# A change to a kernel

A Trainium2 kernel in raw Bass. Each change is traced through the code before it is run; then its result is given, and at the end why.

## The inputs

From the reference program:

~~~python
D_MODEL = 1024
BATCH = 1
SEQ = 512
DEPTH = 2
D_FF = 2816
MLSTM_HEADS = 4
MLSTM_HEAD_DIM = 64
MLSTM_WIDTH = MLSTM_HEADS * MLSTM_HEAD_DIM
MLSTM_CHUNK = 64
SSM_HEADS = 8
SSM_HEAD_DIM = 64
SSM_WIDTH = SSM_HEADS * SSM_HEAD_DIM
SSM_STATE = 128
SSM_GROUPS = 2
SSM_CONV = 4
SSM_CONV_DIM = SSM_WIDTH + 2 * SSM_GROUPS * SSM_STATE
SSM_CHUNK = 128
DIFF_HEADS = 4
DIFF_QK_DIM = 32
DIFF_V_DIM = 64
DIFF_WIDTH = DIFF_HEADS * DIFF_V_DIM
Q_BLOCK = 128
REL_BUCKETS = 32
REL_MAX_DIST = 128
D_MIX = MLSTM_WIDTH + SSM_WIDTH + DIFF_WIDTH
IN_SPLIT_SIZES = (MLSTM_WIDTH, MLSTM_WIDTH, MLSTM_WIDTH, MLSTM_WIDTH, MLSTM_HEADS, MLSTM_HEADS,
                  SSM_WIDTH, SSM_CONV_DIM, SSM_HEADS,
                  2 * DIFF_HEADS * DIFF_QK_DIM, 2 * DIFF_HEADS * DIFF_QK_DIM, DIFF_WIDTH)
D_IN = sum(IN_SPLIT_SIZES)
NORM_EPS = 1e-6
DEPTH_2 = 1
GRID_W = 64
CTX_LEN = 256
MIX_WIDTH = D_MODEL
DN_WIDTH = MIX_WIDTH // 2
DN_HEADS = 4
DN_HEAD_DIM = DN_WIDTH // DN_HEADS
def setup_inputs(seed=0):
    out = dict(first_inputs(seed))
    for name, value in second_inputs(seed + 1).items():
        if name != "x":
            out[name + "_2"] = value
    return out
def setup_inputs(seed=0):
    import zlib
    import numpy as np
    out = dict(_drawn_inputs(seed))
    spreads = {}
    factors = {'ssm_conv_b': 5.277,
     'ctx_2': 6.973,
     'c_ctx_2': 8.0,
     'b_mod_2': 8.0,
     'norm1_2': 8.0,
     'norm2_2': 8.0,
     'a_log_2': 3.73,
     'dn_norm_2': 8.0,
     'pool_scale_2': 4.297,
     'norm_f_2': 2.827}
    for name, (base, spread) in spreads.items():
        noise = np.random.default_rng([zlib.crc32(name.encode()), seed]).standard_normal(out[name].shape)
        drawn = base * np.exp(spread * noise) if base else spread * noise
        out[name] = __import__('jax').numpy.asarray(drawn.astype(out[name].dtype))
    for name, factor in factors.items():
        out[name] = (out[name] * factor).astype(out[name].dtype)
    return out
~~~

## The kernel

This version passes the check below. Parts that the changes do not touch are left out, as marked.

~~~python
import numpy as np
import concourse.bass as bass
import concourse.mybir as mybir
from concourse.alu_op_type import AluOpType as ALU
F32 = mybir.dt.float32
FR = mybir.dt.float32r
U32 = mybir.dt.uint32
ACT = mybir.ActivationFunctionType
AX = mybir.AxisListType.X
T = 512
D = 1024
FF = 2816
NF = FF // 128
BIG = 1.0e30
MEM_AT = 16512
# ... lines 16 to 29 stand in the diff
    for h in range(4):
        sel[h, h] = 1.0
    rel = 511 - np.arange(640)
    n = np.maximum(rel, 0)
    nf = np.maximum(n, 1).astype(np.float32)
    large = 16 + (np.log(nf / np.float32(16)) / np.float32(np.log(8.0)) * np.float32(16)).astype(np.int32)
    bucket = np.where(n < 16, n, np.minimum(large, 31))
    oh = ((bucket[None, :] == np.arange(32)[:, None]) & (rel >= 0)[None, :]).astype(np.float32)
    neg = np.tile(np.where(rel < 0, np.float32(-BIG), np.float32(0.0)), (128, 1))
    box = np.zeros((4, 512, 512), np.float32)
    for g, w in enumerate((2, 4, 8, 16)):
# ... lines 41 to 45 left out
        R = ((np.arange(8)[None] >= lr[:, None]) & (np.arange(8)[None] < hr[:, None])) * 1.0
        C = ((np.arange(64)[None] >= lc[:, None]) & (np.arange(64)[None] < hc[:, None])) * 1.0
        cnt = ((hr - lr)[:, None] * (hc - lc)[None, :]).astype(np.float64).reshape(512)
        K = np.kron(R, C) / cnt[:, None] - np.eye(512)
        box[g] = K.T
# ... lines 51 to 59 left out
    out, at = {}, 0
# ... lines 61 to 67 left out
    def tick(self, key, by=1):
        self.n += by
        assert self.value.setdefault(key, self.n) == self.n, key
        return self.sem, by
    def at(self, key):
        return self.sem, (self.value.get(key, 1) if self.k.counting else self.value[key])
# ... lines 74 to 76 left out
    def tick(self, key, by=1):
        return self.count.tick((self.name, key), by)
    def at(self, key):
        return self.count.at((self.name, key))
# ... lines 81 to 83 left out
    def wait_ge(self, *points):
        for sem, v in points:
            if self.seen.get(sem.name, 0) < v:
                self.seen[sem.name] = v
                self.h.wait_ge(sem, v)
# ... lines 89 to 92 left out
    def __init__(self, k, name, slots, before=None):
        self.slots, self.count, self.released = slots, 0, {}
        self.landed = [k.count(f"{name}{i}") for i in range(len(slots))]
        self.before = before or {}
# ... lines 97 to 108 left out
    def at(self, n):
        return self.landed[n % len(self.slots)].at(n)
    def slot(self, n, w=SLOT):
        return self.slots[n % len(self.slots)][:, 0:w]
def mm(e, out, l, r, start=True, stop=True):
    return e.h.matmul(out, l, r, start=start, stop=stop)
# ... lines 115 to 118 left out
def tt(e, out, a, b, op):
    return e.h.tensor_tensor(out, a, b, op)
def ts(e, out, a, s1, op0, s2=None, op1=None):
    if op1 is None:
        return e.h.tensor_scalar(out, a, s1, None, op0)
    return e.h.tensor_scalar(out, a, s1, s2, op0, op1)
def stt(e, out, a, s, b, op0, op1):
    return e.h.scalar_tensor_tensor(out, a, s, b, op0, op1)
def act(e, out, a, f, bias=0.0, scale=1.0, acc=None):
    if acc is not None:
        return e.h.activation(out, a, f, bias=bias, scale=scale, accum_out=acc)
    return e.h.activation(out, a, f, bias=bias, scale=scale)
# ... lines 131 to 144 left out
class Kernel:
    def __init__(self, nc, A, out_x):
        self.nc, self.A, self.out_x, self.counting = nc, A, out_x, True
        self.counts, self.top, self.where, self.nbuf, self.unit_log = {}, 0, {}, 0, []
        self.NM = 53000
        self.memu = nc.alloc_sbuf_tensor_at("memu", [128, 192], U32, offset=MEM_AT + 4 * self.NM)
        self.bank = [nc.alloc_psum_tensor(f"ps{i}", [128, 512], F32) for i in range(8)]
        al = self.al
        self.ring = Ring(self, "w_landed", [al(SLOT) for _ in range(NSLOT)])
        self.kst = al(128 * len(CONSTS))
        self.K = {n: self.kst[:, i * 128:(i + 1) * 128] for i, n in enumerate(CONSTS)}
        self.CO = {n: i * 128 for i, n in enumerate(CONSTS)}
# ... lines 157 to 165 left out
        self.b4f = al(2048)
        self.bias4 = v3(self.b4f, 4)
# ... lines 168 to 170 left out
        self.two = [al(512), al(512)]
# ... lines 172 to 177 left out
        self.hd = nc.dram_tensor("h_scratch", [T, D], F32)
# ... lines 179 to 185 left out
    def at(self, a, n, dt=F32):
        h = self.nc.alloc_sbuf_tensor_at(f"b{self.nbuf}", [128, n], dt, offset=MEM_AT + 4 * a)
        self.nbuf += 1
        self.where[h.name] = a
        return h[:, :]
    def al(self, n):
        a = self.top
        self.top += (n + 7) // 8 * 8
        assert self.top <= self.NM, (self.top, self.NM)
        return self.at(a, n)
    def reset(self, to=None):
        self.top = self.base if to is None else to
    def fr(self, ap):
        return self.at(self.where[ap.tensor.name] + ap.offset, ap.shape[1], FR)
    def parts(self, hi, lo, n=512):
        h, l = v3(self.fr(hi), 8), v3(self.fr(lo), 8)
        return lambda k: (h[:, k, 0:n], l[:, k, 0:n])
    def col(self, n, i=0, w=1):
        return self.cols[:, self.coff[n][0] + i:self.coff[n][0] + i + w]
    def row(self, n):
        return self.rows[:, self.roff[n][0]:self.roff[n][0] + self.roff[n][1]]
# ... lines 207 to 212 stand in the diff
        self.P, self.S, self.V, self.G = (Part(k.count(f"{kind}_{n}"), name) for n in ("sums", "acts", "vecs", "pools"))
        self.ends = []
    def enter(self, e):
        for c, key in self.before.ends:
            e.wait_ge(c.at(key))
# ... lines 218 to 222 left out
    def __init__(self, kind, n, half, src, tag, nf=8):
        self.kind, self.n, self.half, self.src, self.tag, self.nf = kind, n, half, src, tag, nf
class Dense(Stage):
    after, presplit = None, False
# ... lines 227 to 230 left out
    def add(self, kind, src, w, tag, nf=8):
        n = self.k.ring.reserve(1)
        for half in range(2):
# ... lines 234 to 238 left out
    def ahead(self, i):
# ... lines 240 to 242 left out
        elif self.after is not None:
# ... lines 244 to 266 left out
    def split_act(self, e, i):
        hi, lo, src = self.views(i)
# ... lines 269 to 272 left out
        e.h.copy(hi, src).then_inc(*self.S.tick(("hi", i)))
    def split_dve(self, e, i):
        hi, lo, src = self.views(i)
        e.wait_ge(self.S.at(("hi", i)))
        tt(e, lo, src, hi.bitcast(F32), ALU.subtract).then_inc(*self.V.tick(("lo", i)))
        if self.items[i].half:
            self.k.ring.released[self.items[i].n] = [(self.V, ("lo", i))]
    def fm_pe(self, e, i, bank, n, src, ready, order=range(8)):
        hi, lo, _ = self.views(i)
        e.wait_ge(self.V.at(("lo", i)))
# ... lines 283 to 286 left out
    def tok_pe(self, e, i, bank, src, ready):
        half = self.items[i].half
        w = [self.views(j) for j in (i - half, i - half + 1)]
        e.wait_ge(self.V.at(("lo", i - half + 1)))
        for t in (2 * half, 2 * half + 1):
            c = slice(t * 128, t * 128 + 128)
            for k in range(8):
                hi, lo, _ = w[k // 4]
# ... lines 295 to 312 left out
    def norm_pe(self, e, bank, n, there):
        e.wait_ge(there)
        mm(e, bank[:, 0:n], self.k.K["one"], self.k.nacc[:, 0:n]).then_inc(*self.P.tick("norm"))
    def norm_dve(self, e, bank, n):
        r = self.k.rstd[:, 0:n]
        e.wait_ge(self.P.at("norm"))
        ts(e, r, bank[:, 0:n], 1.0 / D, ALU.mult, EPS, ALU.add).then_inc(*self.V.tick("mean"))
# ... lines 320 to 323 left out
    def scale_act(self, e, n, dst, full=None):
# ... lines 325 to 327 left out
        for k in range(8):
            e.wait_ge(self.V.at(("scaled", k)))
            e.h.copy(dst(k)[0], self.norm_tmp(k, n, full)).then_inc(*self.S.tick(("nhi", k)))
# ... lines 331 to 349 left out
    def small_pe(self, e, bank, w, n, src):
        hi, lo = (v3(x[:, 128 * w:128 * w + 128], 8) for x in (self.k.swh, self.k.swl))
# ... lines 352 to 363 left out
    def small_tr_dve(self, e, bank, nt, dst):
        e.wait_ge(self.P.at("small_tr"))
        e.h.tensor_copy(dst, v3(bank[:, 0:16 * nt], nt)).then_inc(*self.V.tick("small_tr"))
class Modulation(Stage):
# ... lines 368 to 376 left out
        self.ends = [(self.S, ("fm", 7)), (self.V, "Ac"), (self.P, ("fm", 7))]
# ... lines 378 to 419 left out
    def evict(self, e, odd):
        k = self.k
        C = self.S if odd else self.V
# ... lines 423 to 431 left out
    def act(self, e):
        k, A, nc = self.k, self.k.A, self.k.nc
        e.h.dma_start(k.cols, A["cols"]).then_inc(*self.dma["cols"].tick(0, 16))
        e.h.dma_start(k.kst, A["k_const"]).then_inc(*self.dma["k_const"].tick(0, 16))
        e.h.dma_start(k.sel[0:4, :], A["k_sel"]).then_inc(*self.dma["k_sel"].tick(0, 16))
        e.h.dma_start(k.rows, A["rows"]).then_inc(*self.dma["rows"].tick(0, 16))
        e.h.dma_start(self.smw, A["smallw"]).then_inc(*self.dma["smallw"].tick(0, 16))
        e.wait_ge(self.dma["cols"].at(0))
        act(e, self.tmp, k.col("c", 0, 16), ACT.Tanh, scale=0.5).then_inc(*self.S.tick("tanh"))
        self.consts(e)
        e.h.dma_start(self.xt0, A["x"].rearrange("(t p) d -> p t d", p=128)).then_inc(*self.dma["x"].tick(0, 16))
        e.h.copy(k.swh, self.smw).then_inc(*self.S.tick("swh"))
        self.evict(e, 1)
        yield
    def dve(self, e):
        k = self.k
        e.wait_ge(self.S.at("tanh"))
        ts(e, self.tmp, self.tmp, 0.5, ALU.mult, 0.5, ALU.add).then_inc(*self.V.tick("sig"))
# ... lines 450 to 459 left out
        for dst, at, c, n in ((k.A1, 8, 0, "norm1"), (k.A2, 32, 0, "norm2"), (k.Ac, 8, 1, "norm1")):
# ... lines 461 to 466 left out
class Conv(Dense):
    def conv_init(self, raw, n, tmp, tile0, dst, scale):
        self.raw, self.cn, self.ctmp, self.tile0, self.dst, self.scale = raw, n, tmp, tile0, dst, scale
    def put_act(self, e, i, bank, there):
        nr = self.raw.shape[1]
        e.wait_ge(there, self.V.at("zero"))
        if i >= nr:
            e.wait_ge(self.V.at(("conv", i - nr, 3)))
        e.h.copy(self.raw[:, i % nr, 2:self.cn + 2], bank[:, 0:self.cn]).then_inc(*self.S.tick(("raw", i)))
    def conv_dve(self, e, i):
# ... lines 477 to 480 left out
        ts(e, x, r[:, 0:n], k.cols[:, w:w + 1], ALU.mult).then_inc(*self.V.tick(("conv", i, 0)))
# ... lines 482 to 486 left out
        ts(e, y, y, 0.5, ALU.mult, 0.5, ALU.add).then_inc(*self.V.tick(("csig", i)))
        e.wait_ge(self.V.at(("csig", i)))
        tt(e, self.dst(i), x, y, ALU.mult).then_inc(*self.V.tick(("silu", i)))
    def conv_act(self, e, i):
# ... lines 491 to 493 left out
        if self.scale(i) is not None:
            e.wait_ge(self.V.at(("silu", i)))
            act(e, x, self.dst(i), ACT.Square).then_inc(*self.S.tick(("csq", i)))
    def finish_pe(self, e, i, bank):
        e.wait_ge(self.S.at(("csq", i)))
        mm(e, bank[:, 0:self.cn], self.k.K["one"], self.ctmp[i % 2]).then_inc(*self.P.tick(("csum", i)))
    def finish_dve(self, e, i, bank):
        y = self.ctmp[2 + i % 2]
        e.wait_ge(self.P.at(("csum", i)))
        ts(e, y, bank[:, 0:self.cn], EPS, ALU.add).then_inc(*self.V.tick(("cmean", i)))
# ... lines 504 to 512 left out
    def conv_done(self, i):
        return self.V.at(("silu", i) if self.scale(i) is None else ("cfin", i))
class Delta(Stage):
    def __init__(self, k, name, nt, kT, Kt, Vt, qT, ab, O, inputs, al=None):
        super().__init__(k, "delta", name)
        al = al or k.al
        self.nt, self.kT, self.Kt, self.Vt, self.qT, self.ab, self.O, self.inputs = nt, kT, Kt, Vt, qT, ab, O, inputs
        w8 = lambda: v3(al(8 * nt), nt)
        self.a, self.beta, self.x, self.e_, self.u, self.d = (w8() for _ in range(6))
# ... lines 522 to 537 stand in the diff
        return m[:, self.tile(step, j), j:j + 1]
    def cs(self, step, j):
        return slice(self.tile(step, j) * 128, self.tile(step, j) * 128 + 128)
    def half(self, j):
        return (0, 64) if j < 4 else (64, 0)
# ... lines 543 to 548 stand in the diff
            for dr in range(2):
                c = slice(8 * i + 4 * dr, 8 * i + 4 * dr + 4)
                xs = self.x[:, i, 4 * dr:4 * dr + 4]
                mm(e, B[0][:, c], K["LE" if dr == 0 else "GE"], xs)
                mm(e, B[0][:, n8 + c.start:n8 + c.stop], K["GT" if dr == 0 else "LT"], xs)
        mm(e, B[0][:, 2 * n8:3 * n8], K["one"], self.x.rearrange("p a b -> p (a b)")).then_inc(*P.tick("cum"))
        yield
        for s in range(nt):
            for j in J:
                lam = K["LE"] if j < 4 else K["GE"]
                e.wait_ge(V.at((s, j, "XB")))
                if s:
# ... lines 561 to 568 stand in the diff
                e.wait_ge(S.at((s, j, "Ex")))
                p = mm(e, B[j][:, 0:128], kh, kh)
                if self.qT is not None:
                    p = mm(e, B[j][:, 128:256], kh, self.qT[:, j % 4, self.cs(s, j)])
# ... lines 573 to 612 stand in the diff
                if s:
                    e.wait_ge(V.at((s - 1, j, "state")))
                mm(e, B[j][:, 0:128], self.wT[j], k.ctxS[:, j, :]).then_inc(*P.tick((s, j, "wS")))
            yield
            for j in J:
                e.wait_ge(V.at((s, j, "new")))
                p = mm(e, B[j][:, 0:128], self.kt[j], self.uu[j])
                if self.qT is not None:
                    mm(e, B[j][:, 128:256], self.qT[:, j % 4, self.cs(s, j)], k.ctxS[:, j, :])
                    p = mm(e, B[j][:, 256:384], self.W[j], self.uu[j])
                p.then_inc(*P.tick((s, j, "state")))
            yield
    def act(self, e):
        k, P, S, V, G = self.k, self.P, self.S, self.V, self.G
        nt, n8, B = self.nt, 8 * self.nt, k.bank
        self.enter(e)
        e.wait_ge(V.at(("a", nt - 1)))
        act(e, self.d, self.a, ACT.Abs).then_inc(*S.tick("abs"))
        e.wait_ge(S.at("abs"))
        act(e, self.e_, self.d, ACT.Exp, scale=-1.0).then_inc(*S.tick("exp"))
# ... lines 633 to 635 left out
        act(e, self.d[:, 0, :], k.row("al2"), ACT.Exp).then_inc(*S.tick("al"))
# ... lines 637 to 639 left out
        act(e, self.e_, self.e_, ACT.Exp, scale=-1.0).then_inc(*S.tick("bexp"))
        e.wait_ge(V.at("bmin"))
        act(e, self.beta, self.beta, ACT.Exp).then_inc(*S.tick("bnum"))
        e.wait_ge(P.at("cum"))
        act(e, self.eg, v3(B[0][:, 0:n8], nt), ACT.Exp).then_inc(*S.tick("eg"))
        act(e, self.tail, v3(B[0][:, n8:2 * n8], nt), ACT.Exp).then_inc(*S.tick("tail"))
        act(e, self.etot, v3(B[0][:, 2 * n8:3 * n8], nt), ACT.Exp).then_inc(*S.tick("etot"))
        yield
# ... lines 648 to 654 stand in the diff
                if s == 0 and j == 0:
                    e.wait_ge(V.at("bg"))
                if s:
                    e.wait_ge(P.at((s - 1, j, "state")))
                act(e, self.kbg[j], kt_, ACT.Copy, scale=self.sc(self.bg, s, j))
                act(e, self.kt[j], kt_, ACT.Copy, scale=self.sc(self.tail, s, j)).then_inc(*S.tick((s, j, "kt")))
# ... lines 661 to 679 stand in the diff
                e.wait_ge(P.at((s, j, "wu")))
                e.h.copy(self.wT[j], B[j][:, 0:128]).then_inc(*S.tick((s, j, "wT")))
# ... lines 682 to 687 stand in the diff
        self.enter(e)
        for c, key in self.inputs:
            e.wait_ge(c.at(key))
        for i in range(nt):
            tt(e, self.a[:, i, :], self.ab[:, i, 0:8], k.row("dtb2"), ALU.add).then_inc(*V.tick(("a", i)))
        e.wait_ge(S.at("exp"))
        ts(e, self.u, self.e_, 1.0, ALU.add).then_inc(*V.tick("u"))
        e.wait_ge(V.at("u"))
        ts(e, self.d, self.u, -1.0, ALU.add).then_inc(*V.tick("d"))
# ... lines 697 to 702 left out
        e.wait_ge(V.at("soft"), S.at("al"))
        for i in range(nt):
            stt(e, self.x[:, i, :], self.x[:, i, :], -1.0, self.d[:, 0, :], ALU.mult, ALU.mult).then_inc(*V.tick(("x", i)))
        e.wait_ge(S.at("bexp"))
        ts(e, self.e_, self.e_, 1.0, ALU.add).then_inc(*V.tick("bden"))
# ... lines 708 to 713 stand in the diff
        ts(e, self.nb, self.beta, -1.0, ALU.mult).then_inc(*V.tick("nb"))
        e.wait_ge(S.at("eg"))
# ... lines 716 to 724 stand in the diff
                e.wait_ge(P.at((s, j, "kk")), G.at((s, j, "mask")))
                if j == 0 and s == 0:
                    e.wait_ge(V.at("nb"))
                stt(e, self.P_[j], B[j][:, 0:128], self.sc(self.nb, s, j), self.Ex[j][:, 0:128], ALU.mult,
                    ALU.mult).then_inc(*V.tick((s, j, "P")))
                if self.qT is not None:
                    tt(e, self.W[j], B[j][:, 128:256], self.Ex[j][:, 128:256], ALU.mult).then_inc(*V.tick((s, j, "W")))
                ts(e, self.vb[j], vt_, self.sc(self.beta, s, j), ALU.mult).then_inc(*V.tick((s, j, "vb")))
# ... lines 733 to 752 stand in the diff
            for j in self.J:
                e.wait_ge(P.at((s, j, "wu")), S.at((s, j, "wT")))
                e.h.tensor_copy(self.uu[j], B[j][:, 128:256]).then_inc(*V.tick((s, j, "uu")))
            yield
# ... lines 757 to 762 stand in the diff
                st = k.ctxS[:, j, :]
                stt(e, st, st, self.sc(self.etot, s, j), B[j][:, 0:128], ALU.mult, ALU.add).then_inc(
                    *V.tick((s, j, "state")))
                if self.qT is not None:
                    o = self.O[:, self.tile(s, j), (j % 4) * 128:(j % 4) * 128 + 128]
                    stt(e, o, B[j][:, 128:256], self.sc(self.eg, s, j), o, ALU.mult, ALU.add).then_inc(
                        *V.tick((s, j, "o1")))
                    e.wait_ge(V.at((s, j, "o1")))
                    tt(e, o, B[j][:, 256:384], o, ALU.add).then_inc(*V.tick((s, j, "out")))
            yield
# ... lines 773 to 790 stand in the diff
        super().__init__(k, "ctx", "ctx")
        al = k.al
        k.reset()
        self.kT = v3(al(4 * 256), 4)
# ... lines 795 to 802 left out
        self.conv_init(v3(al(8 * 260), 8), 256, [al(256) for _ in range(4)], 4,
                       lambda i: self.kT[:, i, :] if i < 4 else self.vT[:, i - 4, :], lambda i: 1.0 if i < 4 else None)
        self.items, self.nt = [], 2
        for blk in range(4):
            self.add("fm", k.A["win2"][2 + blk], SLOT, (blk,))
        self.number()
        self.dma = k.count("in_ctx")
        self.ends = [(self.V, "S0"), (self.S, ("turn", 3)), (self.P, ("turn", 3))]
# ... lines 811 to 822 left out
    def pe(self, e):
        k, P, S, V = self.k, self.P, self.S, self.V
        self.enter(e)
        e.wait_ge(self.dma.at(0))
        for c in range(8):
            if c == 7:
                e.wait_ge(self.fm_there(0))
            for t in range(2):
                p = k.tr(e, k.bank[c % 7][:, t * 128:t * 128 + 128], self.ct[:, t, c * 128:c * 128 + 128])
# ... lines 832 to 843 left out
        for m in range(4):
            src, _ = self.turn(m)
# ... lines 846 to 850 left out
    def act(self, e):
        k, P, S, V = self.k, self.P, self.S, self.V
        self.enter(e)
        e.h.dma_start(self.ct, k.A["ctx"].rearrange("(t p) d -> p t d", p=128)).then_inc(*self.dma.tick(0, 16))
        for c in range(8):
            if c % 2:
                e.wait_ge(P.at(("fm", c)))
                e.h.copy(self.cT[:, c, :], k.bank[c % 7][:, 0:256]).then_inc(*S.tick(("fm", c)))
            self.stat_act(e, c, self.cT[:, c, :], self.fm_there(c))
        self.scale_act(e, 256, self.hp)
        self.split_act(e, 0)
        self.split_act(e, 1)
        for i in range(8):
            if i + 2 < 8:
                self.split_act(e, i + 2)
            self.put_act(e, i, self.bank(i), P.at(("sum", i)))
            if 0 < i <= 4:
                self.finish_act(e, i - 1)
            self.conv_act(e, i)
        for m in (1, 3):
            e.wait_ge(P.at(("turn", m)))
            e.h.copy(self.turn(m)[1], k.bank[m][:, :]).then_inc(*S.tick(("turn", m)))
        yield
    def dve(self, e):
        k, P, S, V = self.k, self.P, self.S, self.V
# ... lines 876 to 883 left out
        e.h.memset(self.raw, 0.0).then_inc(*V.tick("zero"))
# ... lines 885 to 899 left out
class Start(Stage):
# ... lines 901 to 907 left out
        self.ends = [(self.V, ("add", 7)), (self.P, ("F", 7)), (self.dma["F_out"], 0)]
# ... lines 909 to 918 left out
    def act(self, e):
        k, A = self.k, self.k.A
        self.enter(e)
        e.h.dma_start(self.oh[0:32, :], A["k_oh"]).then_inc(*self.dma["k_oh"].tick(0, 16))
        e.h.dma_start(self.rb[0:32, :], A["rel_bias"]).then_inc(*self.dma["rel_bias"].tick(0, 16))
        e.h.dma_start(self.neg, A["k_neg"]).then_inc(*self.dma["k_neg"].tick(0, 16))
        for c in range(8):
            self.stat_act(e, c, k.xT[:, c, :], self.S.at(("sq", 0)) if c else self.before.V.at((self.before.nt - 1, 7, "state")))
            self.after.pre_act(e, c)
        for i in range(2):
            self.after.split_act(e, i)
        yield
# ... lines 931 to 954 left out
class FFN(Dense):
# ... lines 956 to 958 left out
        al = k.al
# ... lines 960 to 965 left out
        self.items, self.nt = [], 4
# ... lines 967 to 979 left out
        self.ends = [(self.V, ("add", 7)), (self.P, ("sum", len(self.items) - 1))]
# ... lines 981 to 1002 left out
    def pre_dve(self, e, k):
        e.wait_ge(self.S.at(("nhi", k)))
        hi, lo = self.hp(k)
        stt(e, lo, self.k.xT[:, k, :], self.k.col(self.nm, k), hi.bitcast(F32), ALU.mult, ALU.subtract).then_inc(
# ... lines 1007 to 1009 left out
    def pe(self, e):
        k, P, S, V = self.k, self.P, self.S, self.V
        if self.idx0:
            self.enter(e)
        for name, i in self.steps():
            if name == "norm":
                self.norm_pe(e, k.bank[7], 512, self.before.V.at(("add", 7)))
            elif name == "sum":
# ... lines 1018 to 1024 left out
                else:
                    grp = it.tag[1]
                    hi, lo, _ = self.views(i)
                    e.wait_ge(V.at(("lo", i)))
# ... lines 1029 to 1034 left out
    def act(self, e):
        k, P, S, V = self.k, self.P, self.S, self.V
        self.enter(e)
        for name, i in self.steps():
            tag = self.items[min(i, len(self.items) - 1)].tag
            if name == "split":
                self.split_act(e, i)
            elif name == "nsplit":
                self.after.split_act(e, i)
            elif name == "norm":
                e.wait_ge(V.at("recip"))
                act(e, k.rstd, k.rstd, ACT.Sqrt).then_inc(*S.tick("rstd"))
            elif name == "read" and tag[0] == "up":
                f = tag[1]
                grp = self.group(f)
                t, g = k.two[f % 2], self.g[f % 2]
                e.wait_ge(V.at(("g", f)))
                if f >= 2:
                    e.wait_ge(V.at(("alo", f - 2)))
                act(e, t, g, ACT.Tanh, scale=0.5).then_inc(*S.tick(("tanh", f)))
                e.wait_ge(V.at(("both", f)))
                if grp:
                    e.wait_ge(P.at(("sum", self.index["down", grp - 1, 7])))
                e.h.copy(self.ahi[:, f - self.f0[grp], :], t).then_inc(*S.tick(("ahi", f)))
            elif name == "read" and tag[0] == "down" and tag[1] == 3:
                d = tag[2]
                if self.pre_next:
                    self.after.pre_act(e, d)
                self.stat_act(e, d, k.xT[:, d, :], V.at(tag))
            yield
    def dve(self, e):
        k, P, S, V = self.k, self.P, self.S, self.V
# ... lines 1067 to 1102 left out
class Mixer(Dense):
# ... lines 1104 to 1106 left out
        al = k.al
        k.reset()
        self.l, self.nt = l, 4
# ... lines 1110 to 1117 left out
        self.lam, self.lamp, self.bia = al(8), al(64), al(128)
# ... lines 1119 to 1153 left out
        self.np = len(self.items)
# ... lines 1155 to 1158 left out
        self.ends = [(self.V, ("add", 7)), (self.P, ("sum", len(self.items) - 1))]
# ... lines 1160 to 1232 left out
        kind, blk, half = self.items[i].tag
# ... lines 1234 to 1260 left out
    def pe(self, e):
        k, P, S, V, K, B = self.k, self.P, self.S, self.V, self.k.K, self.k.bank
        self.enter(e)
        for name, i in self.steps():
# ... lines 1265 to 1332 left out
            elif name == "dsum":
                e.wait_ge(S.at(("dsq", i)), V.at(("hm", i)))
                mm(e, B[6][:, :], K["b32"], k.two[0]).then_inc(*P.tick(("dsum", i)))
            elif name == "diff":
                self.diff_pe(e, i)
            elif name == "xs":
                e.wait_ge(S.at(("put", self.last_tok, 0)), V.at(("L", 15, 1)))
# ... lines 1340 to 1384 left out
    def diff_pe(self, e, n):
        k, P, S, V, B = self.k, self.P, self.S, self.V, self.k.bank
        if n >= 3:
# ... lines 1388 to 1392 left out
            elif u == 0:
                e.wait_ge(V.at(("L", 0, 0)))
# ... lines 1395 to 1398 left out
        if n < 16:
# ... lines 1400 to 1402 left out
            for c in range(2):
                r0 = (h % 2) * 64 + c * 32
                if n:
                    e.wait_ge(V.at(("L", n - 1, c)))
# ... lines 1407 to 1416 left out
    def diff_act(self, e, n):
        P, S, V, B = self.P, self.S, self.V, self.k.bank
        if n >= 3:
# ... lines 1420 to 1422 left out
            e.h.copy(self.Yd[:, t, h * 64:h * 64 + 64], B[7][:, 0:64]).then_inc(*S.tick(("yd", u)))
        if 2 <= n < 18:
# ... lines 1425 to 1427 left out
            e.h.copy(self.Lg[u % 3][1][:, 0:w], B[6][:, 0:w]).then_inc(*S.tick(("AT", u)))
        if n < 16:
            w, m = (n % 4 + 1) * 128, self.mx[n % 3]
            e.wait_ge(V.at(("neg", n)))
            for c in range(2):
                L = self.Lg[n % 3][c]
                act(e, L[:, 0:w], L[:, 0:w], ACT.Exp, m[:, 2 + c:3 + c], acc=m[:, 4 + c:5 + c]).then_inc(*S.tick(("ex", n, c)))
    def diff_dve(self, e, n):
        P, S, V, B = self.P, self.S, self.V, self.k.bank
        if 1 <= n < 17:
            u = n - 1
            w, m, L = (u % 4 + 1) * 128, self.mx[u % 3], self.Lg[u % 3]
            e.wait_ge(S.at(("ex", u, 1)))
            e.h.reciprocal(m[:, 6:8], m[:, 4:6]).then_inc(*V.tick(("rsum", u)))
            e.wait_ge(V.at(("rsum", u)))
            tt(e, m[:, 8:9], m[:, 7:8], self.lam[:, 5:6], ALU.mult).then_inc(*V.tick(("lamr", u)))
            e.wait_ge(V.at(("lamr", u)))
            ts(e, L[1][:, 0:w], L[1][:, 0:w], m[:, 8:9], ALU.mult).then_inc(*V.tick(("second", u)))
            e.wait_ge(V.at(("second", u)))
            stt(e, L[0][:, 0:w], L[0][:, 0:w], m[:, 6:7], L[1][:, 0:w], ALU.mult, ALU.subtract).then_inc(*V.tick(("Aw", u)))
        if n < 16:
            h, t, x = n // 4, n % 4, n % 3
            w, m = (t + 1) * 128, self.mx[x]
            for c in range(2):
# ... lines 1452 to 1456 left out
                stt(e, self.Lg[x][c][:, 0:w], B[2 + c][:, 0:w], 32.0 ** -0.5, self.k.bias4[:, h, 512 - w:512], ALU.mult,
                    ALU.add).then_inc(*V.tick(("L", n, c)))
            for c in range(2):
                e.wait_ge(V.at(("L", n, c)))
                e.h.reduce_max(m[:, c:c + 1], self.Lg[x][c][:, 0:w], AX).then_inc(*V.tick(("max", n, c)))
            e.wait_ge(V.at(("max", n, 1)))
            ts(e, m[:, 2:4], m[:, 0:2], -1.0, ALU.mult).then_inc(*V.tick(("neg", n)))
    def act(self, e):
        k, P, S, V, B = self.k, self.P, self.S, self.V, self.k.bank
        self.enter(e)
        for name, i in self.steps():
# ... lines 1468 to 1473 left out
            elif name == "sum" and i < self.np:
                it = self.items[i]
                if it.kind == "fm":
# ... lines 1477 to 1479 left out
                    e.h.copy(self.put(i), B[self.bank(i)][:, :]).then_inc(*S.tick(("put", i, 0)))
# ... lines 1481 to 1488 left out
                else:
# ... lines 1490 to 1492 left out
                    e.h.copy(self.put(i), src).then_inc(*S.tick(("put", i, 0)))
# ... lines 1494 to 1501 left out
            elif name == "gates":
# ... lines 1503 to 1505 left out
                act(e, self.e1, self.d1, ACT.Exp, scale=-1.0).then_inc(*S.tick("gexp"))
                act(e, self.alog, k.row(f"al_{self.l}"), ACT.Exp).then_inc(*S.tick("gal"))
                e.wait_ge(V.at("gu"))
                act(e, self.Lc, self.u1, ACT.Ln).then_inc(*S.tick("gln"))
            elif name == "mt":
                e.wait_ge(V.at("mt"))
                act(e, self.em, self.mt, ACT.Exp, scale=-1.0).then_inc(*S.tick("em"))
                e.wait_ge(V.at("lamsum"))
                act(e, self.lam[:, 2:4], self.lam[:, 0:2], ACT.Exp).then_inc(*S.tick("lamexp"))
# ... lines 1515 to 1540 left out
            elif name == "xs":
                self.silu_act(e, 7)
                e.wait_ge(P.at(("sum", self.np - 1)))
                for j in (1, 3):
                    e.wait_ge(P.at(("xs", j)))
                    e.h.copy(self.XS[:, :, j * 128:j * 128 + 128], v3(B[j][:, :], 4)).then_inc(*S.tick(("xs", j)))
# ... lines 1547 to 1558 left out
            elif name == "sA":
                h, x = i, i % 2
                if h % 4 == 0:
                    for s in (1, 3):
# ... lines 1563 to 1565 left out
                        e.h.copy(self.CB[:, s, s * 128:512], B[s][:, s * 128:512]).then_inc(*S.tick(("CB", h // 4, s)))
# ... lines 1567 to 1586 left out
            elif name == "turn":
                e.wait_ge(P.at(("turn", i)))
                e.h.copy(self.op(i)[0], B[self.turn_bank(i)][:, :]).then_inc(*S.tick(("yhi", i)))
# ... lines 1590 to 1597 left out
    def dve(self, e):
        k, P, S, V, K, B = self.k, self.P, self.S, self.V, self.k.K, self.k.bank
        self.enter(e)
        for name, i in self.steps():
# ... lines 1602 to 1613 left out
            elif name == "sum" and i < self.np:
# ... lines 1615 to 1617 left out
                elif it.tag[0] == "mo" and it.half:
                    mof = self.mo.rearrange("p a b -> p (a b)")
                    e.wait_ge(S.at("motanh"))
                    ts(e, mof, mof, 0.5, ALU.mult, 0.5, ALU.add).then_inc(*V.tick("mosig"))
# ... lines 1622 to 1744 left out
        V, S, l = self.V, self.S, self.l
# ... lines 1746 to 1772 left out
        k, S, V = self.k, self.S, self.V
# ... lines 1774 to 1786 left out
        S, V = self.S, self.V
# ... lines 1788 to 1792 left out
    def gate_dve(self, e, name):
        k, P, S, V, B = self.k, self.P, self.S, self.V, self.k.bank
# ... lines 1795 to 1831 left out
        elif name == "mt":
            lam, lr, pr = self.lam, k.row(f"lam_{self.l}"), self.lamp
# ... lines 1834 to 1843 left out
class Mixer2(Conv):
    def __init__(self, k):
        super().__init__(k, "mixb", "mixb")
        al = k.al
        k.reset()
        self.nt = 4
        self.qkf = al(4096)
        self.qT, self.kT = v3(self.qkf[:, 0:2048], 4), v3(self.qkf[:, 2048:4096], 4)
# ... lines 1852 to 1873 left out
        self.ends = [(self.V, "O"), (self.S, ("mT", 3)), (self.P, ("pool", 3))]
# ... lines 1875 to 1907 left out
        kind, blk, half = self.items[i].tag
# ... lines 1909 to 1914 left out
    def pe(self, e):
        k, P, S, V, B = self.k, self.P, self.S, self.V, self.k.bank
        self.enter(e)
        for name, i in self.steps():
# ... lines 1919 to 1939 left out
            elif name == "turn":
# ... lines 1941 to 1946 left out
                src, _ = self.turn(i)
# ... lines 1948 to 1969 left out
    def act(self, e):
        k, P, S, V, B = self.k, self.P, self.S, self.V, self.k.bank
        self.enter(e)
        e.h.dma_start(self.poolw, k.A["poolw"]).then_inc(*self.dma.tick(0, 16))
        for name, i in self.steps():
            if name == "split":
                self.split_act(e, i)
            elif name == "norm":
                self.scale_act(e, 512, self.hp)
            elif name == "sum":
                it = self.items[i]
                if it.kind == "fm":
                    c = self.conv_of(i)
                    self.put_act(e, c, B[4 + c % 2], P.at(("sum", i)))
                else:
                    e.wait_ge(P.at(("sum", i)))
                    e.h.copy(self.tok_to(i), v3(B[it.half][:, :], 2)).then_inc(*S.tick(("tok", i)))
            elif name == "finish":
                self.finish_act(e, i)
            elif name == "conv":
                self.conv_act(e, i)
            elif name == "gate":
                e.wait_ge(S.at(("tok", self.last_gate - 1 + i // 2)))
                if i >= 2:
                    e.wait_ge(V.at(("gate", i - 2)))
                act(e, k.two[i % 2], self.gate[:, i, :], ACT.Tanh, scale=0.5).then_inc(*S.tick(("gtanh", i)))
            elif name == "turn" and i % 2:
                e.wait_ge(P.at(("turn", i)))
                e.h.copy(self.turn(i)[1], B[i % 6][:, :]).then_inc(*S.tick(("turn", i)))
            elif name == "box":
                e.wait_ge(P.at(("box", i)), V.at(("conv", 11, 3)))
                e.h.copy(self.mT[:, i, :], B[2 * (i % 2)][:, :]).then_inc(*S.tick(("mT", i)))
            yield
    def dve(self, e):
        k, P, S, V, B = self.k, self.P, self.S, self.V, self.k.bank
# ... lines 2005 to 2038 left out
        self.m, self.nt = m, 4
# ... lines 2040 to 2046 left out
        self.ends = [(self.V, ("add", 7)), (self.P, ("sum", 7))]
# ... lines 2048 to 2054 left out
        k, P, S, V, B = self.k, self.P, self.S, self.V, self.k.bank
# ... lines 2056 to 2066 left out
    def act(self, e):
        k, P, S, V, B = self.k, self.P, self.S, self.V, self.k.bank
        self.enter(e)
        for c in range(16):
            act(e, self.sq[:, 128 * c:128 * c + 128], self.piece(c), ACT.Square, acc=self.ms[:, c:c + 1]).then_inc(
                *S.tick(("ssq", c)))
        e.wait_ge(V.at("recip"))
        act(e, self.ms, self.ms, ACT.Sqrt).then_inc(*S.tick("rstd"))
        self.split_act(e, 0)
        e.wait_ge(S.at(("ssq", 15)))
        for c in range(4):
            e.wait_ge(P.at(("turn", c)))
            e.h.copy(self.op(c)[0], B[c][:, :]).then_inc(*S.tick(("yhi", c)))
        for c in range(4):
            e.h.copy(self.op(4 + c)[0], self.m.poolT[:, c, :]).then_inc(*S.tick(("yhi", 4 + c)))
        self.split_act(e, 1)
        for i in range(8):
            if i + 2 < 8:
                self.split_act(e, i + 2)
            self.stat_act(e, i, k.xT[:, i, :], V.at(("x", i)))
        yield
    def dve(self, e):
        k, P, S, V, B, ms = self.k, self.P, self.S, self.V, self.k.bank, self.ms
# ... lines 2090 to 2115 left out
class Experts(Dense):
    def __init__(self, k, m):
        super().__init__(k, "exp", "exp")
        al = k.al
# ... lines 2120 to 2126 left out
        self.ex = self.wk
# ... lines 2128 to 2144 left out
        self.ends = [(self.V, ("add", 7)), (self.P, ("y", 7, 7))]
# ... lines 2146 to 2154 left out
        self.ring.before[9] = self.ring.before[10] = [(self.P, ("ht", 7))]
# ... lines 2156 to 2187 left out
        k, P, S, V = self.k, self.P, self.S, self.V
# ... lines 2189 to 2198 left out
        k, P, S, V, B = self.k, self.P, self.S, self.V, self.k.bank
# ... lines 2200 to 2243 left out
        k, P, S, V, B = self.k, self.P, self.S, self.V, self.k.bank
# ... lines 2245 to 2286 left out
        P, V = self.P, self.V
# ... lines 2288 to 2301 left out
        k, P, S, V, B, lg, mx = self.k, self.P, self.S, self.V, self.k.bank, self.lg, self.mx
# ... lines 2303 to 2356 left out
    def pool(self, e):
        k, P, V, G = self.k, self.P, self.V, self.G
# ... lines 2359 to 2381 left out
        k, P, S, V, B = self.k, self.P, self.S, self.V, self.k.bank
# ... lines 2383 to 2393 left out
    def act(self, e):
        k, P, S, V, B = self.k, self.P, self.S, self.V, self.k.bank
        r = k.rstd
        self.enter(e)
        e.wait_ge(V.at("recip"))
        act(e, r, r, ACT.Sqrt).then_inc(*S.tick("rstd"))
        for i in range(4):
            e.wait_ge(P.at(("ot", 2 * i + 1)))
            e.h.copy(self.ot[i][:, 512:1024], B[(2 * i + 1) % 6][:, :]).then_inc(*S.tick(("ot", 2 * i + 1)))
            e.wait_ge(V.at(("ot", 2 * i)), S.at(("ot", 2 * i + 1)))
            e.h.dma_start(k.out_x[i * 128:(i + 1) * 128, :], self.ot[i]).then_inc(*self.dma[i].tick(0, 16))
        yield
    def dve(self, e):
        k, P, S, V, B = self.k, self.P, self.S, self.V, self.k.bank
# ... lines 2408 to 2435 left out
        b.before = a
# ... lines 2437 to 2488 left out
    two = lambda a: a.reshape(4, 2, 128, -1).transpose(0, 2, 1, 3).reshape(4, 128, -1)
# ... lines 2490 to 2543 left out
def kernel(**inputs):
# ... lines 2545 to 2548 left out
    A = {n[3:]: nc.dram_tensor(n, a.shape, mybir.dt.from_np(a.dtype), kind="ExternalInput").ap()
# ... lines 2550 to 2554 left out
~~~

## The check

Each version is built for the chip and then run in the instruction-level simulator with its race detector on. The run must end, and the outputs must be finite and agree with the reference within bounds. A version can fail by a data race, a semaphore race, a deadlock, NaN or inf, wrong values, a read of memory that it has not written, or a refusal by the build. The simulator fills memory that was never written with NaN and refuses most reads of bytes that still belong to an earlier tile.

## Change 1, to the kernel above

~~~diff
--- before.py
+++ after.py
@@ -16,14 +16,14 @@
 EPS = 1e-6
 NSLOT = 4
 SLOT = 2048
-CONSTS = ["ident", "one", "b32", "GT", "LE", "LT", "GE", "NEGU", "bd"]
+CONSTS = ["ident", "one", "b32", "GT", "LE", "LT", "GE", "NEGU", "I2"]
 def const_arrays():
     p = np.arange(128)[:, None]
     j = np.arange(128)[None, :]
     c = {
         "ident": p == j, "one": np.ones((128, 128)), "b32": (p // 32 == j // 32) / 32.0,
         "GT": p > j, "LE": p <= j, "LT": p < j, "GE": p >= j,
-        "NEGU": np.where(p <= j, 0.0, BIG), "bd": p // 64 == j // 64,
+        "NEGU": np.where(p <= j, 0.0, BIG), "I2": p % 64 == j % 64,
     }
     k = np.concatenate([np.asarray(c[n], np.float32) for n in CONSTS], 1)
     sel = np.zeros((4, 4, 128), np.float32)
@@ -207,6 +207,8 @@
     def tr(self, e, out, i):
         n = i.shape[0]
         return e.h.transpose(out, i, self.K["ident"][0:n, 0:n])
+    def tr64(self, e, out, i, r):
+        return mm(e, out, i, self.K["ident"][r:r + 64, r:r + 64])
 class Stage:
     def __init__(self, k, kind, name):
         self.k, self.name = k, name
@@ -522,16 +524,17 @@
         self.nb, self.eg, self.bg, self.tail, self.etot = (w8() for _ in range(5))
         part = lambda m, o: [m[:, o + 128 * q:o + 128 * q + 128] for q in range(8)]
         self.XB, self.kbg, self.vb, self.kt = (part(k.hTf, 1024 * q) for q in range(4))
-        self.P_, self.Tb = part(k.b4f, 0), part(k.b4f, 1024)
-        self.Ex = [al(256) for _ in range(8)]
+        self.P_, self.YT = part(k.b4f, 0), part(k.b4f, 1024)
+        self.nx = 128 if qT is None else 256
+        self.Ex = [al(self.nx) for _ in range(8)]
         self.wT, self.uu = part(al(1024), 0), part(al(1024), 0)
         self.W = part(al(1024), 0) if qT is not None else None
-        self.LB = [al(384) for _ in range(8)]
-        self.Yb = [al(64) for _ in range(8)]
+        self.LB = [al(192) for _ in range(8)]
+        self.TT = part(al(1024), 0)
         self.J = range(8)
         self.last = "state" if qT is None else "out"
         n = nt - 1
-        self.ends = [(self.V, (n, 7, self.last)), (self.P, (n, 7, "state")), (self.S, (n, 7, "wT")), (self.G, (n, 7, "bd"))]
+        self.ends = [(self.V, (n, 7, self.last)), (self.P, (n, 7, "state")), (self.S, (n, 7, "wT")), (self.G, (n, 7, "mask"))]
     def tile(self, step, j):
         return step if j < 4 else self.nt - 1 - step
     def sc(self, m, step, j):
@@ -543,6 +546,7 @@
     def pe(self, e):
         k, P, S, V, G, K, J = self.k, self.P, self.S, self.V, self.G, self.k.K, self.J
         B, nt, n8 = k.bank, self.nt, 8 * self.nt
+        R = (slice(0, 64), slice(64, 128))
         self.enter(e)
         e.wait_ge(V.at(("x", nt - 1)))
         for i in range(nt):
@@ -561,8 +565,10 @@
                     e.wait_ge(V.at((s - 1, j, self.last)))
                 elif j == 0:
                     e.wait_ge(S.at("etot"))
-                mm(e, B[j][:, 0:128], lam, self.XB[j])
-                mm(e, B[j][:, 128:256], self.XB[j], lam).then_inc(*P.tick((s, j, "ex")))
+                p = mm(e, B[j][:, 0:128], lam, self.XB[j])
+                if self.qT is not None:
+                    p = mm(e, B[j][:, 128:256], self.XB[j], lam)
+                p.then_inc(*P.tick((s, j, "ex")))
             yield
             for j in J:
                 kh = self.kT[:, j % 4, self.cs(s, j)]
@@ -573,40 +579,41 @@
                 p.then_inc(*P.tick((s, j, "kk")))
             yield
             for j in J:
-                e.wait_ge(G.at((s, j, "bd")))
+                e.wait_ge(V.at((s, j, "P")))
                 if self.qT is not None:
                     e.wait_ge(V.at((s, j, "W")))
-                k.tr(e, B[j][:, 0:128], self.LB[j][:, 0:128]).then_inc(*P.tick((s, j, "tr")))
+                for r in R:
+                    p = k.tr64(e, B[j][r, 0:64], self.P_[j][r, r], r.start)
+                p.then_inc(*P.tick((s, j, "tr")))
             yield
             for lev in range(6):
                 for j in J:
-                    L = self.LB[j]
+                    L, A = self.LB[j], [self.P_[j][r, r] if lev == 0 else self.LB[j][r, 0:64] for r in R]
                     e.wait_ge(V.at((s, j, "T", lev if lev > 1 else 0)), S.at((s, j, "L", lev)))
-                    if lev == 5:
-                        mm(e, B[j][:, 256:384], L[:, 0:128], L[:, 256:384]).then_inc(*P.tick((s, j, "lev", lev)))
-                    else:
-                        hi = 256 if lev == 0 else 384
-                        mm(e, B[j][:, 128:hi], L[:, 0:128], L[:, 128:hi])
-                        mm(e, B[j][:, 0:128], L[:, 128:256], L[:, 0:128]).then_inc(*P.tick((s, j, "lev", lev)))
+                    lo, hi = (128 if lev == 5 else 64), (128 if lev == 0 else 192)
+                    for r, a in zip(R, A):
+                        p = mm(e, B[j][r, lo:hi], a, L[r, lo:hi])
+                    if lev < 5:
+                        for r, a in zip(R, A):
+                            p = mm(e, B[j][r, 0:64], L[r, 64:128], a)
+                    p.then_inc(*P.tick((s, j, "lev", lev)))
                 yield
             for j in J:
-                TT, (lo, hi) = self.LB[j][:, 256:384], self.half(j)
+                TT, (lo, hi) = self.TT[j], self.half(j)
                 e.wait_ge(V.at((s, j, "T", 6)))
-                k.tr(e, B[j][:, 0:128], TT)
-                mm(e, B[j][lo:lo + 64, 128:192], self.P_[j][hi:hi + 64, lo:lo + 64], TT[hi:hi + 64, hi:hi + 64]).then_inc(
+                k.tr64(e, B[j][lo:lo + 64, 0:64], TT[lo:lo + 64, lo:lo + 64], lo)
+                mm(e, B[j][lo:lo + 64, 64:128], self.P_[j][hi:hi + 64, lo:lo + 64], TT[hi:hi + 64, hi:hi + 64]).then_inc(
                     *P.tick((s, j, "Y")))
             yield
             for j in J:
-                lo, hi = self.half(j)
-                e.wait_ge(S.at((s, j, "Yb")))
-                mm(e, B[j][lo:lo + 64, 0:64], self.Tb[j][lo:lo + 64, lo:lo + 64], self.Yb[j][lo:lo + 64, :]).then_inc(
-                    *P.tick((s, j, "off")))
+                YT, lo = self.YT[j], self.half(j)[0]
+                e.wait_ge(S.at((s, j, "YT")))
+                mm(e, B[j][lo:lo + 64, 0:64], YT[lo:lo + 64, 0:64], YT[lo:lo + 64, 64:128]).then_inc(*P.tick((s, j, "off")))
             yield
             for j in J:
-                TT = self.LB[j][:, 256:384]
                 e.wait_ge(V.at((s, j, "off")), S.at((s, j, "kt")), V.at((s, j, "vb")))
-                mm(e, B[j][:, 0:128], self.kbg[j], TT)
-                mm(e, B[j][:, 128:256], TT, self.vb[j]).then_inc(*P.tick((s, j, "wu")))
+                mm(e, B[j][:, 0:128], self.kbg[j], self.TT[j])
+                mm(e, B[j][:, 128:256], self.TT[j], self.vb[j]).then_inc(*P.tick((s, j, "wu")))
             yield
             for j in J:
                 e.wait_ge(S.at((s, j, "wT")), V.at((s, j, "uu")))
@@ -648,7 +655,7 @@
         for s in range(nt):
             for j in self.J:
                 e.wait_ge(P.at((s, j, "ex")))
-                act(e, self.Ex[j], B[j][:, 0:256], ACT.Exp).then_inc(*S.tick((s, j, "Ex")))
+                act(e, self.Ex[j], B[j][:, 0:self.nx], ACT.Exp).then_inc(*S.tick((s, j, "Ex")))
             yield
             for j in self.J:
                 kt_ = self.Kt[:, self.tile(s, j), (j % 4) * 128:(j % 4) * 128 + 128]
@@ -661,19 +668,18 @@
             yield
             for j in self.J:
                 e.wait_ge(P.at((s, j, "tr")))
-                e.h.copy(self.LB[j][:, 128:256], B[j][:, 0:128]).then_inc(*S.tick((s, j, "L", 0)))
+                e.h.copy(self.LB[j][:, 64:128], B[j][:, 0:64]).then_inc(*S.tick((s, j, "L", 0)))
             yield
             for lev in range(6):
                 for j in self.J:
                     if lev < 5:
                         e.wait_ge(P.at((s, j, "lev", lev)))
-                        e.h.copy(self.LB[j][:, 0:256], B[j][:, 0:256]).then_inc(*S.tick((s, j, "L", lev + 1)))
+                        e.h.copy(self.LB[j][:, 0:128], B[j][:, 0:128]).then_inc(*S.tick((s, j, "L", lev + 1)))
                 yield
             for j in self.J:
                 lo = self.half(j)[0]
                 e.wait_ge(P.at((s, j, "Y")))
-                e.h.copy(self.Tb[j], B[j][:, 0:128])
-                e.h.copy(self.Yb[j][lo:lo + 64, :], B[j][lo:lo + 64, 128:192]).then_inc(*S.tick((s, j, "Yb")))
+                e.h.copy(self.YT[j][lo:lo + 64, :], B[j][lo:lo + 64, 0:128]).then_inc(*S.tick((s, j, "YT")))
             yield
             yield
             for j in self.J:
@@ -682,6 +688,11 @@
             yield
             yield
             yield
+    def weights_dve(self, e, s, j):
+        K = self.k.K
+        if s:
+            e.wait_ge(self.P.at((s - 1, j, "ex")))
+        ts(e, self.XB[j], K["GT"] if j < 4 else K["LT"], self.sc(self.x, s, j), ALU.mult).then_inc(*self.V.tick((s, j, "XB")))
     def dve(self, e):
         k, P, S, V, G, K = self.k, self.P, self.S, self.V, self.G, self.k.K
         nt, B = self.nt, k.bank
@@ -708,6 +719,9 @@
         ts(e, self.beta, self.ab[:, :, 8:16], 0.0, ALU.min).then_inc(*V.tick("bmin"))
         e.wait_ge(V.at("bden"))
         e.h.reciprocal(self.e_, self.e_).then_inc(*V.tick("brec"))
+        e.wait_ge(V.at(("x", nt - 1)))
+        for j in self.J:
+            self.weights_dve(e, 0, j)
         e.wait_ge(V.at("brec"), S.at("bnum"))
         tt(e, self.beta, self.beta, self.e_, ALU.mult).then_inc(*V.tick("beta"))
         e.wait_ge(V.at("beta"))
@@ -716,9 +730,6 @@
         tt(e, self.bg, self.beta, self.eg, ALU.mult).then_inc(*V.tick("bg"))
         yield
         for s in range(nt):
-            for j in self.J:
-                ts(e, self.XB[j], K["GT"] if j < 4 else K["LT"], self.sc(self.x, s, j), ALU.mult).then_inc(
-                    *V.tick((s, j, "XB")))
             yield
             for j in self.J:
                 vt_ = self.Vt[:, self.tile(s, j), (j % 4) * 128:(j % 4) * 128 + 128]
@@ -733,20 +744,27 @@
             yield
             for j in self.J:
                 e.wait_ge(P.at((s, j, "tr")), S.at((s, j, "L", 0)))
-                tt(e, self.LB[j][:, 256:384], B[j][:, 0:128], K["ident"], ALU.add).then_inc(*V.tick((s, j, "T", 0)))
+                tt(e, self.LB[j][:, 128:192], B[j][:, 0:64], K["I2"][:, 0:64], ALU.add).then_inc(*V.tick((s, j, "T", 0)))
             yield
             for lev in range(6):
                 for j in self.J:
-                    if lev:
-                        TT = self.LB[j][:, 256:384]
-                        e.wait_ge(P.at((s, j, "lev", lev)))
-                        if lev < 5:
-                            e.wait_ge(S.at((s, j, "L", lev + 1)))
-                        tt(e, TT, B[j][:, 256:384], TT, ALU.add).then_inc(*V.tick((s, j, "T", lev + 1)))
+                    T = self.LB[j][:, 128:192]
+                    if lev == 0:
+                        continue
+                    e.wait_ge(P.at((s, j, "lev", lev)))
+                    if lev < 5:
+                        e.wait_ge(S.at((s, j, "L", lev + 1)))
+                        tt(e, T, B[j][:, 128:192], T, ALU.add).then_inc(*V.tick((s, j, "T", lev + 1)))
+                    else:
+                        if j == 0 and s == 0:
+                            e.wait_ge(G.at("zero"))
+                        for r in (slice(0, 64), slice(64, 128)):
+                            t = tt(e, self.TT[j][r, r], B[j][r, 128:192], T[r, :], ALU.add)
+                        t.then_inc(*V.tick((s, j, "T", lev + 1)))
                 yield
             yield
             for j in self.J:
-                TT, (lo, hi) = self.LB[j][:, 256:384], self.half(j)
+                TT, (lo, hi) = self.TT[j], self.half(j)
                 e.wait_ge(P.at((s, j, "off")))
                 e.h.tensor_copy(TT[lo:lo + 64, hi:hi + 64], B[j][lo:lo + 64, 0:64]).then_inc(*V.tick((s, j, "off")))
             yield
@@ -757,6 +775,8 @@
             for j in self.J:
                 e.wait_ge(P.at((s, j, "wS")), V.at((s, j, "uu")))
                 stt(e, self.uu[j], B[j][:, 0:128], -1.0, self.uu[j], ALU.mult, ALU.add).then_inc(*V.tick((s, j, "new")))
+                if s + 1 < nt:
+                    self.weights_dve(e, s + 1, j)
             yield
             for j in self.J:
                 e.wait_ge(P.at((s, j, "state")))
@@ -773,18 +793,17 @@
     def pool(self, e):
         k, S, V, G = self.k, self.S, self.V, self.G
         self.enter(e)
+        for t in self.TT:
+            z = e.h.memset(t, 0.0)
+        z.then_inc(*G.tick("zero"))
         yield
         for s in range(self.nt):
             for j in self.J:
                 m0 = k.CO["GT"] if j < 4 else k.CO["LT"]
                 e.wait_ge(S.at((s, j, "Ex")))
-                tt(e, self.Ex[j], self.Ex[j], k.kst[:, m0:m0 + 256], ALU.mult).then_inc(*G.tick((s, j, "mask")))
-            yield
-            for j in self.J:
-                e.wait_ge(V.at((s, j, "P")))
-                tt(e, self.LB[j][:, 0:128], self.P_[j], k.K["bd"], ALU.mult).then_inc(*G.tick((s, j, "bd")))
-            yield
-            for _ in range(12):
+                tt(e, self.Ex[j], self.Ex[j], k.kst[:, m0:m0 + self.nx], ALU.mult).then_inc(*G.tick((s, j, "mask")))
+            yield
+            for _ in range(13):
                 yield
 class Context(Conv):
     def __init__(self, k):
~~~

### Trace

1. The hunks in order.
 - CONSTS: `"bd"` becomes `"I2"`; still nine blocks of 128.
 - `tr64`: a plain matmul against a 64x64 corner of `ident`.
 - `Delta.__init__`: `Ex` has width `nx` (128 or 256), `LB` 192, `Yb` goes, `TT` (8x128) arrives, `Tb` becomes `YT`; `ends` names G "mask".
 - `pe`: "ex" has one or two matmuls; "tr", "lev", "Y" and "off" work on 64-row halves; "wu" reads `self.TT`.
 - `act`: narrower copies, and one `YT` copy.
 - `dve`: `XB` moves to `weights_dve`; T is 64 wide; T6 goes to `TT`.
 - `pool`: memset of `TT`, tick "zero"; the bd multiply goes.

2. Constants. `p % 64 == j % 64` sliced `[:, 0:64]` is an identity in rows 0:64 and again in rows 64:128. `GT, LE, LT, GE` keep their places, so `m0:m0 + 256` is GT|LE or LT|GE, and with `nx` 128 only GT or LT. Whether an omitted line still reads `K["bd"]` cannot be seen. The printed uses of it are all removed.

3. Space per Delta, in floats. Before: Ex 2048 + LB 3072 + Yb 512 = 5632. After, with `qT`: 2048 + 1536 + 1024 = 4608. It shrinks, and shrinks by 1024 more without `qT`.

4. Is the algebra kept? "tr": `out = P_[r,r].T @ I = P^T`, put in partitions r, columns 0:64. ACT copies it to `LB[:, 64:128]`, and DVE writes T0 = P^T + I to `LB[:, 128:192]`.
 - lev 0: lo 64, hi 128. `B[r,64:128] = P.T @ P^T`, the transpose of P squared. `B[r,0:64] = (P^T).T @ P`, P squared. ACT copies 0:128 over `LB[:, 0:128]`.
 - lev 1: A = P², columns 64:192 give (P⁴)^T and (P²)^T T; DVE adds the latter into T.
 - lev 4 leaves P³² in `LB[:, 0:64]`. lev 5 has lo 128, hi 192 and no second pair; DVE writes T + (P³²)^T T to `TT[r, r]`.
 That is the full series to P⁶³, enough for a strictly triangular 64-block.

5. Does any lev 0 operand come from unwritten bytes? `A` is `P_[j][r, r]` at lev 0, so the unwritten `LB[:, 0:64]` is not read. `L[r, 64:128]` is covered by S ("L", 0). The lev 0 ACT copy reads B columns 0:128, and both pairs over both halves fill them.

6. Waits of the level loop. DVE ticks T 0, then T 2 to T 6. PE asks for `lev if lev > 1 else 0`: 0, 0, 2, 3, 4, 5. Each exists, and "Y" asks for 6. For lev 1 to 4 DVE waits P lev and S L lev+1, so ACT and DVE never read the bank together. PE waits for both before rewriting. At lev 5 ACT makes no copy and DVE waits on P, after PE waited on S L 5. DVE's read of T at lev 5 follows its T5 write through PE's wait on T5.

7. The removed G "bd" wait. PE now waits V "P", and V "W" where `qT` exists, before "tr" overwrites bank j. "P" and "W" are the only DVE readers of that bank there. In the next step DVE overwrites `P_` only after P kk of that step, which PE issues after the old Y matmul; matmuls complete in program order, as the Trainium skill's TensorE page states.

8. TT off the diagonal. Forward, half = (0, 64): "off" writes `TT[0:64, 64:128]`; rows 64:128, columns 0:64 must stay zero. Backward is the mirror. Who writes the zeros? Pool's eight memsets, after `self.enter(e)`, with "zero" on the eighth. Each Q7 core works in order and completion needs all eight cores, so the last tick covers all tiles. DVE waits G "zero" at s=0, j=0 before its first TT write. PE reads full TT only after V "off", so it inherits that order for every j. Later steps rewrite only the diagonal blocks and the same off block.

9. Y and off. `tr64` puts TT[lo,lo]^T in `B[lo, 0:64]`, and the second matmul puts `P_[hi, lo].T @ TT[hi, hi]` in `B[lo, 64:128]`. ACT copies `[lo, 0:128]` to YT; "off" takes `YT[:, 0:64].T @ YT[:, 64:128]` = TT[lo,lo] times Y, as before with Tb and Yb. DVE copies it after P "off", and "wu" waits V "off".

10. Row tiles. In the R pairs the first matmul is row tile 0 into partitions 0:64 and the second row tile 64 into 64:128: different quadrants of one bank. In "Y" the two matmuls are different: `tr64` reads rows lo, the next reads rows hi, and both write quadrants lo of bank j, with no wait between them. The PSUM page of the Trainium skill says two TensorE writes from different row tiles of one tiling mode into one bank × quadrant collide. The old first matmul used all 128 rows, hence another mode. Their columns, 0:64 and 64:128, are disjoint, so nothing is lost by overlap of bytes. The hazard on silicon is genuine; the printed lines do not decide whether the simulator's detector models overlap within the PE queue. This stays open.

11. XB moved. For s=0 it is written after `enter`, the inputs wait and `V.at(("x", nt - 1))`, with no wait on PE; PE's first reader waits V XB. For s+1 it is written in the "new" loop after `P.at((s, j, "ex"))`, the last reader of XB[j]. The final trip is guarded by `s + 1 < nt`. PE at step s+1 waits V XB, then V `(s, j, last)`, which guards the bank. No cycle: "new" at s depends only on PE of s.

12. Narrow Ex. Without `qT` PE writes 0:128, ACT reads 0:128 and Pool masks 0:128. DVE uses `Ex[:, 0:128]` for P, and W is skipped. No unwritten column is read.

13. Operand legality. T6: PSUM `B[r, 128:192]`, SBUF `T[r, :]`, output `TT[r, r]` all start in the same quadrant; T0 starts at 0. Pool touches SBUF only. Matmul starts 0 and 64 are legal tile positions. YT is written on rows lo only and read on rows lo only.

14. Yields. Pool per step was 1 + 1 + 12 = 14, now 1 + 13 = 14. DVE keeps the yield where XB stood; ACT and PE counts are unchanged. The G end (n, 7, "mask") is Pool's last tick.

15. Weighing. Values, counts, the zero fill and WAR orders close. The riskiest new access is the "Y" pair, two row tiles into one bank and quadrants; its order rests on in-order matmuls and disjoint columns, with only the collision rule against it. For the new TT zeros the closing line is `e.wait_ge(G.at("zero"))`. A pass is forecast, with a PSUM conflict as the main alternative.

Verdict before the run: it passes the check (chance of passing: 68 in 100).

### Result

The version failed with a data race.

~~~text
PsumBankConflict: PSUM bank conflict (core 0): PE WRITE(ps0) and the earlier PE WRITE(ps0) both use PSUM bank 0, partitions 0-31, and nothing orders them: the earlier instruction is PE instruction #649 and engine PE is only synchronized with PE instructions through #634. PSUM collision: two Tensor Engine matmuls from different row tiles (stationary operands at SBUF partitions 0 and 64, tiling mode 64x64) write the same PSUM bank quadrant (partitions 0-63 and 0-63) without ordering. The PE array runs different row tiles of one tiling mode concurrently; on trn2 this is NRT error 1004 (PSUM_COLLISION) at 4 or more fp32 columns per matmul and silently wrong sums at 1-2 columns.
Prior Instruction I-12731 :  PE Matmult wait:S[delta_vecs]>=80 out=[dt.float32@ps0_set:[[512, 64], [1, 64]]] in=[dt.float32@b4_54_set:[[1152, 64], [1, 64]], dt.float32@b80_130_set:[[1024, 64], [1, 64]]] start_tensor_calc=True stop_tensor_calc=True tile_size=(64, 64) tile_position=(0, 0) 
Current Instruction I-12732 :  PE Matmult out=[dt.float32@ps0_set+64:[[512, 64], [1, 64]]] in=[dt.float32@b80_130_set+65600:[[1024, 64], [1, 64]], dt.float32@b15_65_set+131072:[[2048, 64], [1, 64]]] start_tensor_calc=True stop_tensor_calc=True tile_size=(64, 64) tile_position=(64, 0)  update:S[delta_sums]++1
~~~

## Trying a fix

Step 10 left this open. At j = 0, the `tr64` of "Y" is I-12731 at tile_position (0, 0), and the next `mm` is I-12732 at (64, 0). Both write ps0, partitions 0-63, unordered. The second must wait for the first to complete, for all eight j.

~~~diff
--- before.py
+++ after.py
@@ -602,5 +602,8 @@
                 TT, (lo, hi) = self.TT[j], self.half(j)
                 e.wait_ge(V.at((s, j, "T", 6)))
-                k.tr64(e, B[j][lo:lo + 64, 0:64], TT[lo:lo + 64, lo:lo + 64], lo)
+                k.tr64(e, B[j][lo:lo + 64, 0:64], TT[lo:lo + 64, lo:lo + 64], lo).then_inc(*P.tick((s, j, "Tt")))
+            for j in J:
+                TT, (lo, hi) = self.TT[j], self.half(j)
+                e.wait_ge(P.at((s, j, "Tt")))
                 mm(e, B[j][lo:lo + 64, 64:128], self.P_[j][hi:hi + 64, lo:lo + 64], TT[hi:hi + 64, hi:hi + 64]).then_inc(
                     *P.tick((s, j, "Y")))
~~~

Each transpose now raises the stage's P count, and PE waits for that count before the other row tile writes the bank. T 6 of every j needs nothing from "Y", so two loops cannot deadlock, and no yield is added. The pairs in "tr" and "lev" write different quadrants; "off" follows "Y" through ACT. What remains is a fault hidden behind this one, such as the early Pool memset in the Delta with `qT`. Chance of passing: 85 in 100.

The patched version passed the check.

The run confirms that a completion wait between the two row tiles satisfies the check, with no further fault that the check finds; the patched version was not run on a chip. The patch cures the fault. The two "Y" matmuls of each j no longer overlap, and the second matmul of j = 0 now also queues behind all eight transposes.

## Why change 1 failed

The deciding rule is in the message and on the Trainium skill's PSUM page: different row tiles of one tiling mode may not write one bank quadrant without ordering, whichever columns they take. On trn2 this pair, 64 fp32 columns wide, can be expected to raise error 1004; that rests on the page's measurement. Before the change, `k.tr(e, B[j][:, 0:128], TT)` used all 128 rows, so the pair did not share a 64x64 mode.

The trace in hindsight. Step 10 found the exact pair and stated the deciding rule, then left it open: "the printed lines do not decide whether the simulator's detector models overlap within the PE queue". The page's rule needs no such knowledge. The remark "nothing is lost by overlap of bytes" answers the wrong question, since the rule goes by bank and quadrant.

Step 15 weighed this wrongly: "its order rests on in-order matmuls and disjoint columns". In-order completion does not keep row tiles from running at once; their starts are about 4 ns apart, and the synchronization between them is left to software. Both stood against the forecast of a pass, though step 15 did name a PSUM conflict as the main alternative.

Step 10 was right that the R pairs write different quadrants and that the old first matmul used another mode. Steps 8, 9 and 11, on the zeros of `TT`, the algebra of "Y" and the moved `XB`, hold on the printed lines, and the patched version passed with all three left as they were.

To carry over. When a 128-row matmul is cut to a 64-row tile, list the row tile, mode, bank and output quadrants of each neighbouring matmul. Two writes from different row tiles of one mode to one bank quadrant must be ordered by completion, through a direct wait, a chain of waits through other engines or an explicit drain, even with disjoint columns and in one queue; writes to different banks or quadrants need no such order.
